# A change to a kernel

A Trainium2 kernel in Tile. Each change is traced through the code before it is run; then its result is given, and at the end why.

## The inputs

From the reference program:

~~~python
D_MODEL = 2048
BATCH = 1
SEQ = 256
DEPTH = 2
N_MIXERS = 2
N_CONV_LAYERS = (DEPTH + 1) // 2
N_GLA_LAYERS = DEPTH // 2
CONV_WIDTH = 31
GLA_HEADS = 4
GLA_DK = D_MODEL // 2
GLA_DV = D_MODEL
GLA_HEAD_K = GLA_DK // GLA_HEADS
GLA_HEAD_V = GLA_DV // GLA_HEADS
GLA_GATE_RANK = 16
GLA_GATE_TAU = 16.0
GLA_CHUNK = 64
GLA_IN_WIDTH = 2 * GLA_DK + 2 * GLA_DV + GLA_GATE_RANK
D_FF = -(-8 * D_MODEL // (3 * 256)) * 256
N_MOD = 6
EPS = 1e-6
kernel_name = "hybrid_conformerconv_gla_sandwich_adaln"
_drawn_inputs = setup_inputs
def setup_inputs(seed: int = 0) -> dict:
    key = jax.random.key(seed)
    ks = iter(jax.random.split(key, 32))
    D = D_MODEL
    def nrm(shape, scale):
        return jax.random.normal(next(ks), shape, jnp.float32) * scale
    def gain(shape):
        return 1.0 + nrm(shape, 0.02)
    return {
        "x": nrm((BATCH, SEQ, D), 1.0),
        "c": nrm((BATCH, D), 1.0),
        "w_ada": nrm((DEPTH, D, N_MOD * D), D ** -0.5),
        "b_ada": nrm((DEPTH, N_MOD * D), 0.02),
        "pre_mix_g": gain((DEPTH, D)),
        "post_mix_g": gain((DEPTH, D)),
        "pre_ffn_g": gain((DEPTH, D)),
        "post_ffn_g": gain((DEPTH, D)),
        "conv_w_pw1": nrm((N_CONV_LAYERS, D, 2 * D), D ** -0.5),
        "conv_b_pw1": nrm((N_CONV_LAYERS, 2 * D), 0.02),
        "conv_w_dw": nrm((N_CONV_LAYERS, CONV_WIDTH, D), CONV_WIDTH ** -0.5),
        "conv_b_dw": nrm((N_CONV_LAYERS, D), 0.02),
        "conv_ln_g": gain((N_CONV_LAYERS, D)),
        "conv_ln_b": nrm((N_CONV_LAYERS, D), 0.02),
        "conv_w_pw2": nrm((N_CONV_LAYERS, D, D), D ** -0.5),
        "conv_b_pw2": nrm((N_CONV_LAYERS, D), 0.02),
        "gla_w_in": nrm((N_GLA_LAYERS, D, GLA_IN_WIDTH), D ** -0.5),
        "gla_w_gate_up": nrm((N_GLA_LAYERS, GLA_GATE_RANK, GLA_DK), GLA_GATE_RANK ** -0.5),
        "gla_b_gate": nrm((N_GLA_LAYERS, GLA_DK), 0.02),
        "gla_norm_g": gain((N_GLA_LAYERS, GLA_DV)),
        "gla_w_out": nrm((N_GLA_LAYERS, GLA_DV, D), GLA_DV ** -0.5),
        "ffn_w_in": nrm((DEPTH, D, 2 * D_FF), D ** -0.5),
        "ffn_w_out": nrm((DEPTH, D_FF, D), D_FF ** -0.5),
    }
def setup_inputs(seed=0):
    import zlib
    import numpy as np
    out = dict(_drawn_inputs(seed))
    spreads = {}
    factors = {'post_mix_g': 3.116,
     'post_ffn_g': 3.977,
     'conv_b_pw1': 4.207,
     'conv_ln_g': 3.003,
     'gla_b_gate': 8.0,
     'gla_norm_g': 179.471,
     'conv_ln_b': 4.084,
     'conv_b_pw2': 2.7}
    for name, (base, spread) in spreads.items():
        noise = np.random.default_rng([zlib.crc32(name.encode()), seed]).standard_normal(out[name].shape)
        drawn = base * np.exp(spread * noise) if base else spread * noise
        out[name] = __import__('jax').numpy.asarray(drawn.astype(out[name].dtype))
    for name, factor in factors.items():
        out[name] = (out[name] * factor).astype(out[name].dtype)
    return out
~~~

## The kernel

This version passes the check below. Lines that stand in the diff are not repeated here, as marked.

~~~python
from contextlib import ExitStack
import concourse.bass as bass
import concourse.tile as tile
from concourse import mybir
from concourse._compat import with_exitstack
F32 = mybir.dt.float32
F32R = mybir.dt.float32r
I8 = mybir.dt.int8
AF = mybir.ActivationFunctionType
ALU = mybir.AluOpType
PSUM = bass.MemoryType.PSUM
P = 128
D = 2048
KD = D // P
T = 256
FF = 5632
KF = FF // P
KH = KF // 2
WIDTH = 31
PAD = WIDTH - 1
HEADS = 4
DK = 1024
KK = DK // P
RANK = 16
EPS = 1e-6
# ... lines 26 to 32 stand in the diff
PW1_OBS = [ob for i in range(KD) for ob in (i, KD + i)]
AQK_OBS = [2 * KK] + [ob for h in range(HEADS) for ob in (2 * h, 2 * h + 1, KK + 2 * h, KK + 2 * h + 1)]
def ffn_in_obs(half):
# ... lines 36 to 42 stand in the diff
    "wo": block_order(list(range(KD)), KD, 0),
}
for _l in range(2):
    ORDERS[f"in{_l}0"] = block_order(ffn_in_obs(0), KD, GROUP)
    ORDERS[f"in{_l}1"] = block_order(ffn_in_obs(1), KD, 0)
    for _h in range(2):
        ORDERS[f"out{_l}{_h}"] = block_order(list(range(KD)), KH, 0)
def spread(main, extra):
    out, done = [], 0
    for i, m in enumerate(main):
        out.append(m)
        want = (i + 1) * len(extra) // len(main)
        out.extend(extra[done:want])
        done = want
    return out
def tile_order():
    def w(name):
# ... lines 60 to 67 stand in the diff
    return order
COLS = {}
_at = 0
# ... lines 71 to 77 stand in the diff
NCOLS = _at
@with_exitstack
def trunk(ctx: ExitStack, tc: tile.TileContext, a: dict, out: bass.AP):
    nc = tc.nc
    const = ctx.enter_context(tc.tile_pool(name="const", bufs=1))
    rawp = ctx.enter_context(tc.tile_pool(name="rawp", bufs=5))
    hip = ctx.enter_context(tc.tile_pool(name="hip", bufs=4))
    lop = ctx.enter_context(tc.tile_pool(name="lop", bufs=4))
    tmp = ctx.enter_context(tc.tile_pool(name="tmp", bufs=2))
    ps = ctx.enter_context(tc.tile_pool(name="ps", bufs=4, space=PSUM))
# ... lines 88 to 101 stand in the diff
        return par[:, COLS[name][0] + i : COLS[name][0] + i + n]
    ones = const.tile([P, P], F32, tag="ones", name="ones")
    nc.vector.memset(ones, 1.0)
    mean_w = const.tile([P, P], F32, tag="mean_w", name="mean_w")
    nc.vector.memset(mean_w, 1.0 / D)
    inv_d = mean_w[:, 0:1]
    inv_e = const.tile([P, 1], F32, tag="inv_e", name="inv_e")
    nc.vector.memset(inv_e, HEADS / D)
    mhalf = const.tile([P, 2], F32, tag="mhalf", name="mhalf")
    nc.vector.memset(mhalf, -0.5)
    mod = const.tile([P, 2 * 6 * KD], F32, tag="mod", name="mod")
    der = const.tile([P, 8, KD], F32, tag="der", name="der")
# ... lines 114 to 153 stand in the diff
            lo = lop.tile([P, HALF * P], F32R, tag="lo", name=f"lo{state['emitted']}")
            nc.scalar.copy(hi, part)
            eng.tensor_tensor(out=lo, in0=part, in1=hi.bitcast(F32), op=ALU.subtract)
            halves[state["emitted"]] = (hi, lo)
            state["emitted"] += 1
    def pump(upto):
        while state["emitted"] <= upto and state["next"] < len(order):
            pump_one()
    def next_half():
# ... lines 163 to 168 stand in the diff
        for idx, (ob, k) in enumerate(ORDERS[name]):
            if idx % HALF == 0:
                w_hi, w_lo = next_half()
            if ob not in live:
                live[ob] = [ps.tile([P, 512], F32, tag="mm", name=f"{name}_{ob}")[:, :T], 0]
            acc, n = live[ob]
            s = slice((idx % HALF) * P, (idx % HALF + 1) * P)
            x_hi, x_lo = act(k)
            nc.tensor.matmul(acc, w_hi[:, s], x_hi, start=n == 0, stop=False)
            nc.tensor.matmul(acc, w_hi[:, s], x_lo, start=False, stop=False)
            nc.tensor.matmul(acc, w_lo[:, s], x_hi, start=False, stop=n == kts - 1)
            live[ob][1] = n + 1
            if n == kts - 1:
                live.pop(ob)
                on_done(ob, acc)
                if step is not None:
                    step()
    def h_act(k):
        return h_hi[:, k, :], h_lo[:, k, :]
    def sum_sq(ssp, sq, w, first, last):
        for t in range(2):
            nc.tensor.matmul(
                ssp[:, t : t + 1], sq[:, t * P : (t + 1) * P], w,
                start=first and t == 0, stop=last, skip_group_check=True,
# ... lines 193 to 254 stand in the diff
            nc.vector.memset(u[:, :PAD], 0.0)
        mean = ps2.tile([P, 512], F32, tag="rb", name="mean")[:, :T]
        first = {}
        def conv_done(ob, acc):
            if ob < KD:
                first[ob] = acc
                return
            b = ob - KD
            xa = first.pop(b)
            sg = cv.tile([P, T], F32, tag="sg", name=f"sg{b}", bufs=2)
            nc.scalar.activation(out=sg, in_=acc, func=AF.Sigmoid, bias=col("conv_b_pw1", ob))
            u = up[b % 3]
            nc.vector.scalar_tensor_tensor(
                out=u[:, PAD:], in0=xa, scalar=col("conv_b_pw1", b), in1=sg, op0=ALU.add, op1=ALU.mult
# ... lines 269 to 275 stand in the diff
                        out=o, in0=u[:, w : w + T], scalar1=cw, scalar2=col("conv_b_dw", b), op0=ALU.mult, op1=ALU.add
                    )
                elif w == 1:
                    nc.vector.tensor_scalar(out=o, in0=u[:, w : w + T], scalar1=cw, scalar2=None, op0=ALU.mult)
                else:
# ... lines 281 to 287 stand in the diff
        product("pw1", KD, h_act, conv_done)
        ssl = new_ss("ssl")
        for k in range(KD):
            nc.vector.tensor_tensor(out=uc[:, k, :], in0=uc[:, k, :], in1=mean, op=ALU.subtract)
            sq = new_sq(f"l_sq{k}")
            nc.scalar.square(sq, uc[:, k, :])
# ... lines 294 to 330 stand in the diff
                    i = ob - KF
                    g = gates.pop(i)
# ... lines 333 to 357 stand in the diff
        nc.vector.memset(sc0, 0.0)
        nc.vector.memset(sc1, 0.0)
        vt = y.rearrange("p (t k) n -> p t (k n)", t=2)
        with tc.tile_pool(name="scores", bufs=1) as sp:
            wgu = sp.tile([RANK, DK], F32, tag="wgu", name="wgu")
            nc.sync.dma_start(out=wgu, in_=a["wgu"])
            at = sp.tile([P, T], F32, tag="at", name="at")
            bc = sp.tile([P, KK, T], F32, tag="bc", name="bc")
            gm = y[:, :KK, :]
            keep = sp.tile([P, T], F32, tag="keep", name="keep")
            nc.vector.memset(keep, 1.0)
            work = []
            def gates():
                nc.scalar.preload_act_table_set("natural_log_exp_and_others")
                for j in range(KK):
                    z = ps2.tile([P, 512], F32, tag="acc", name=f"z{j}", bufs=2)[:, :T]
                    nc.tensor.matmul(z, wgu[:, j * P : (j + 1) * P], at[:RANK, :], start=True, stop=True)
                    bg = col("gla_b_gate", j)
                    nc.scalar.activation(out=bc[:, j, :], in_=z, func=AF.Abs, bias=bg)
                    nc.vector.tensor_scalar(
                        out=gm[:, j, :], in0=z, scalar1=bg, scalar2=0.0, op0=ALU.add, op1=ALU.min
                    )
                nc.scalar.activation(out=bc, in_=bc, func=AF.Exp, scale=-1.0)
                nc.scalar.activation(out=bc, in_=bc, func=AF.Ln, bias=1.0)
                nc.vector.tensor_tensor(out=gm, in0=gm, in1=bc, op=ALU.subtract)
                for j in range(KK):
                    nc.vector.tensor_tensor_scan(
                        out=bc[:, j, :], data0=keep, data1=gm[:, j, :], initial=0.0, op0=ALU.mult, op1=ALU.add
                    )
            qk = {}
            def level(h, s):
                q, k = qk[h]
                n = 2 * T // (2 * s)
                src = bc[:, 2 * h : 2 * h + 2, :].rearrange("p k (m s) -> p (k m) s", s=2 * s)
                e = sp.tile([P, 2, T], F32, tag="e", name=f"e{h}_{s}", bufs=3)
                ev = e.rearrange("p k (m s) -> p (k m) s", s=2 * s)
                nc.vector.tensor_tensor(
                    out=ev, in0=src, in1=src[:, :, s - 1 : s].to_broadcast([P, n, 2 * s]), op=ALU.subtract
                )
                for w, sgn, m in ((slice(0, s), -1.0, k), (slice(s, 2 * s), 1.0, q)):
                    nc.scalar.activation(out=ev[:, :, w], in_=ev[:, :, w], func=AF.Exp, scale=sgn / 16.0)
                    mv = m.rearrange("p k (m s) -> p (k m) s", s=2 * s)
                    nc.vector.tensor_tensor(out=ev[:, :, w], in0=ev[:, :, w], in1=mv[:, :, w], op=ALU.mult)
                sps = ps2.tile([P, 512], F32, tag="acc", name=f"s{h}_{s}", bufs=2)
                if s == P:
                    for j in range(2):
                        nc.tensor.matmul(sps[:, :P], e[:, j, :P], e[:, j, P:], start=j == 0, stop=j == 1)
                    nc.scalar.copy(sc0[:, h, P:], sps[:, :P])
                    return
                merge(h, sps, e, e, {64: 0, 32: 1, 16: 2, 8: 3, 4: 4, 2: 5, 1: 6}[s])
            def merge(h, sps, lhs, rhs, m):
                for t in range(2):
                    c = slice(t * P, (t + 1) * P)
                    for j in range(2):
                        nc.tensor.matmul(sps[:, c], lhs[:, j, c], rhs[:, j, c], start=j == 0, stop=j == 1)
                nc.vector.copy_predicated(sc0[:, h, :P], masks[:, m, :], sps[:, :P])
                nc.vector.copy_predicated(sc1[:, h, :], masks[:, m, :], sps[:, P:T])
            def diagonal(h):
                q, k = qk[h]
                sps = ps2.tile([P, 512], F32, tag="acc", name=f"s{h}_0", bufs=2)
                merge(h, sps, k, q, 7)
            def aqk_done(ob, acc):
                if ob == 2 * KK:
                    nc.scalar.copy(at[:RANK, :], acc[:RANK, :])
                    gates()
                    return
                h = (ob % KK) // 2
                if h not in qk:
                    qk[h] = [
                        sp.tile([P, 2, T], F32, tag=tag, name=f"{tag}{h}", bufs=HEADS) for tag in ("q", "k")
                    ]
                which = ob // KK
                nc.scalar.activation(
                    out=qk[h][which][:, ob % 2, :], in_=acc, func=AF.Copy, scale=1.0 if which else 0.0625
                )
                if which and ob % 2:
                    work.extend((h, s) for s in (128, 64, 32, 16, 8, 4, 2, 1, 0))
            def step(n=1):
                for _ in range(n):
                    if work:
                        h, s = work.pop(0)
                        if s:
                            level(h, s)
                        else:
                            diagonal(h)
            product("aqk", KD, h_act, aqk_done, step)
            accs = {}
            for idx, (ob, k) in enumerate(ORDERS["v"]):
                if idx % HALF == 0:
                    w_hi, w_lo = next_half()
                if ob % 4:
                    continue
                g = ob // 4
                if k == 0:
                    accs = [ps.tile([P, 512], F32, tag="mm", name=f"v{g}_{t}") for t in range(2)]
                s = slice((idx % HALF) * P, (idx % HALF + 4) * P)
                for t in range(2):
                    c = slice(t * P, (t + 1) * P)
                    nc.tensor.matmul(accs[t], h_hi[:, k, c], w_hi[:, s], start=k == 0, stop=False)
                    nc.tensor.matmul(accs[t], h_hi[:, k, c], w_lo[:, s], start=False, stop=False)
                    nc.tensor.matmul(accs[t], h_lo[:, k, c], w_hi[:, s], start=False, stop=k == KD - 1)
                if k == KD - 1:
                    for t in range(2):
                        nc.scalar.copy(vt[:, t, g * 512 : (g + 1) * 512], accs[t])
                if k % 2:
                    step()
            step(len(work))
        with tc.tile_pool(name="og", bufs=1) as op:
            o_hi = op.tile([P, KD, T], F32R, tag="o_hi", name="o_hi")
            o_lo = op.tile([P, KD, T], F32R, tag="o_lo", name="o_lo")
# ... lines 468 to 474 stand in the diff
                    nc.tensor.matmul(po, vt[:, 0, e], sc0[:, h, :], start=True, stop=False)
# ... lines 476 to 510 stand in the diff
    from concourse.bass_utils import run_bass_kernel_spmd
    f = {k: np.asarray(v) for k, v in inputs.items()}
    def tiles(w, name):
        seq = np.array(ORDERS[name])
        k, n = w.shape
        blocks = w.reshape(k // P, P, n // P, P)[seq[:, 1], :, seq[:, 0], :]
        t = blocks.reshape(len(seq) // TILE, TILE, P, P).transpose(0, 2, 1, 3)
        return np.ascontiguousarray(t).reshape(len(seq) // TILE, P, TILE * P)
    def columns(v):
        return v.reshape(-1, P).T
# ... lines 521 to 534 stand in the diff
        m[:, n, :] = (i > j) & ((i // (2 * s)) == (j // (2 * s))) & ((i // s) != (j // s))
    m[:, 7, :] = i == j
    arr["masks"] = m
    arr["ident"] = np.eye(P, dtype=np.float32)
    arr["pw1"] = tiles(f["conv_w_pw1"][0], "pw1")
    arr["pw2"] = tiles(f["conv_w_pw2"][0], "pw2")
    w_in = f["gla_w_in"][0]
    aqk = np.zeros((D, 2 * DK + P), w_in.dtype)
    aqk[:, : 2 * DK] = w_in[:, : 2 * DK]
    aqk[:, 2 * DK : 2 * DK + RANK] = w_in[:, 2 * DK + 2 * D :]
    arr["aqk"] = tiles(aqk, "aqk")
    arr["v"] = tiles(w_in[:, 2 * DK : 2 * DK + D], "v")
    arr["r"] = tiles(w_in[:, 2 * DK + D : 2 * DK + 2 * D], "r")
    arr["wo"] = tiles(f["gla_w_out"][0], "wo")
    arr["wgu"] = np.ascontiguousarray(f["gla_w_gate_up"][0])
    for l in range(2):
        for h in range(2):
            arr[f"in{l}{h}"] = tiles(f["ffn_w_in"][l], f"in{l}{h}")
            arr[f"out{l}{h}"] = tiles(f["ffn_w_out"][l][h * KH * P : (h + 1) * KH * P], f"out{l}{h}")
    nc = bacc.Bacc("TRN2", target_bir_lowering=False, num_devices=1)
    arrays, aps = {}, {}
    for name, v in arr.items():
        arrays[f"in_{name}_dram"] = v
        aps[name] = nc.dram_tensor(f"in_{name}_dram", v.shape, mybir.dt.from_np(v.dtype), kind="ExternalInput").ap()
    out = nc.dram_tensor("out_0_dram", (P, KD, T), F32, kind="ExternalOutput").ap()
    with tile.TileContext(nc) as tc:
        trunk(tc, aps, out)
    res = run_bass_kernel_spmd(nc, [arrays], core_ids=[0])
    got = np.asarray(res.results[0]["out_0_dram"])
    return np.ascontiguousarray(got.transpose(2, 1, 0).reshape(1, T, D))
~~~

## The check

Each version is built for the chip and then run in the instruction-level simulator with its race detector on. The run must end, and the outputs must be finite and agree with the reference within bounds. A version can fail by a data race, a semaphore race, a deadlock, NaN or inf, wrong values, a read of memory that it has not written, or a refusal by the build. The simulator fills memory that was never written with NaN and refuses most reads of bytes that still belong to an earlier tile. Tile gives a tile its slot at its first write; tiles of one tag take their slots in the order in which the code first writes them, while other ready work may be reordered; a deadlock over slots is found when the kernel is built.

## Change 1, to the kernel above

~~~diff
--- before.py
+++ after.py
@@ -26,7 +26,9 @@
 GROUP = 4
 TILE = 16
 HALF = 8
+POOL_TILES = 4
 SH1, SC1, GT1, SH2, SC2, GT2 = range(6)
+PE_CHUNKS = (GT1, SC2, SH2)
 def block_order(obs, kt, group):
     head, rest = obs[:group], obs[group:]
     return [(ob, k) for k in range(kt) for ob in head] + [(ob, k) for ob in rest for k in range(kt)]
@@ -36,7 +38,7 @@
     return [ob for i in range(half * KH, (half + 1) * KH) for ob in (i, KF + i)]
 ORDERS = {
     "pw1": block_order(PW1_OBS, KD, GROUP),
-    "pw2": block_order(list(range(KD)), KD, 0),
+    "pw2": block_order(list(range(KD)), KD, GROUP),
     "aqk": block_order(AQK_OBS, KD, GROUP),
     "v": [(4 * g + j, k) for g in range(4) for k in range(KD) for j in range(4)],
     "r": block_order(list(range(KD)), KD, 0),
@@ -60,8 +62,18 @@
         return [("w", name, i) for i in range(len(ORDERS[name]) // TILE)]
     def ada(layer, *chunks):
         return [("ada", layer, c * KD + i) for c in chunks for i in range(KD)]
-    order = ada(0, SC1, SH1) + w("pw1") + ada(0, GT1) + w("pw2") + ada(0, SC2, SH2)
-    order += spread(w("in00") + w("out00") + w("in01") + w("out01"), ada(0, GT2) + ada(1, SC1, SH1, GT1))
+    def adap(*chunks):
+        return [("adap", PE_CHUNKS.index(c), k) for c in chunks for k in range(KD)]
+    pw1, pw2 = w("pw1"), w("pw2")
+    late = adap(*PE_CHUNKS)
+    order = ada(0, SC1)
+    order[2:2] = [("par", 0, 0)]
+    order[4:4] = [("x", 0, 0)]
+    order += spread(ada(0, SH1), pw1[:GROUP])
+    order += spread(pw1[GROUP:], late[:28]) + late[28:36]
+    order += spread(pw2, late[36:])
+    ffn0 = w("in00") + w("out00") + w("in01") + w("out01")
+    order += spread(ffn0, ada(0, GT2) + ada(1, SC1, SH1, GT1) + [("masks", 0, 0)])
     order += w("aqk") + w("v")
     order += spread(w("r") + w("wo"), ada(1, SC2, SH2))
     order += spread(w("in10") + w("out10") + w("in11") + w("out11"), ada(1, GT2))
@@ -71,7 +83,7 @@
 for _name, _n in [
     ("pre_mix_g", 2 * KD), ("post_mix_g", 2 * KD), ("pre_ffn_g", 2 * KD), ("post_ffn_g", 2 * KD),
     ("conv_b_pw1", 2 * KD), ("conv_b_dw", KD), ("conv_ln_g", KD), ("conv_ln_b", KD), ("conv_b_pw2", KD),
-    ("gla_norm_g", KD), ("gla_b_gate", KK), ("b_ada", 2 * 6 * KD), ("conv_w_dw", KD * WIDTH),
+    ("gla_norm_g", KD), ("gla_b_gate", KK), ("b_ada", 2 * 6 * KD),
 ]:
     COLS[_name] = (_at, _n)
     _at += _n
@@ -88,14 +100,15 @@
     ps2 = ctx.enter_context(tc.tile_pool(name="ps2", bufs=1, space=PSUM))
     cb = const.tile([P, D], F32, tag="cb", name="cb")
     nc.sync.dma_start(out=cb, in_=a["c"].to_broadcast([P, D]))
-    x = const.tile([P, KD, T], F32, tag="x", name="x")
-    nc.sync.dma_start(out=x, in_=a["x"])
-    par = const.tile([P, NCOLS], F32, tag="par", name="par")
-    nc.sync.dma_start(out=par, in_=a["par"])
-    masks = const.tile([P, 8, P], I8, tag="masks", name="masks")
+    cc = const.tile([P, KD], F32, tag="cc", name="cc")
+    nc.sync.dma_start(out=cc, in_=a["ccol"])
     ident = const.tile([P, P], F32, tag="ident", name="ident")
     nc.sync.dma_start(out=ident, in_=a["ident"])
+    x = const.tile([P, KD, T], F32, tag="x", name="x")
+    par = const.tile([P, NCOLS], F32, tag="par", name="par")
+    masks = const.tile([P, 8, P], I8, tag="masks", name="masks")
     nc.scalar.activation(out=cb, in_=cb, func=AF.Silu)
+    nc.scalar.activation(out=cc, in_=cc, func=AF.Silu)
     def col(name, i):
         return par[:, COLS[name][0] + i : COLS[name][0] + i + 1]
     def cols(name, i, n):
@@ -114,40 +127,99 @@
     h_hi = const.tile([P, KD, T], F32R, tag="h_hi", name="h_hi")
     h_lo = const.tile([P, KD, T], F32R, tag="h_lo", name="h_lo")
     y = const.tile([P, KD, T], F32, tag="y", name="y")
-    masks_f = y[:, :4, :].rearrange("p k t -> p (k t)").rearrange("p (m n) -> p m n", m=8)
-    nc.sync.dma_start(out=masks_f, in_=a["masks"])
-    nc.vector.tensor_copy(masks, masks_f)
+    s_y = const.tile([P, T], F32, tag="s_y", name="s_y")
+    s_z = const.tile([P, T], F32, tag="s_z", name="s_z")
+    s_xz = const.tile([P, T], F32, tag="s_xz", name="s_xz")
+    s_xx = const.tile([P, T], F32, tag="s_xx", name="s_xx")
     order = tile_order()
     ahead = 3
     state = {"next": 0, "emitted": 0, "used": 0}
     halves = {}
+    waiting = []
     def modcol(layer, n, k=1):
         at = layer * 6 * KD + n
         return mod[:, at : at + k]
-    def gained(layer, chunk, name):
-        kind = {SC1: 0, GT1: 1, SC2: 2, GT2: 3}[chunk]
-        return der[:, layer * 4 + kind, :], cols(name, layer * KD, KD)
+    def chunk_done(layer, chunk):
+        m = modcol(layer, chunk * KD, KD)
+        kinds = {SC1: (0, "pre_mix_g"), GT1: (1, "post_mix_g"), SC2: (2, "pre_ffn_g"), GT2: (3, "post_ffn_g")}
+        if chunk in kinds:
+            kind, g = kinds[chunk]
+            nc.vector.scalar_tensor_tensor(
+                out=der[:, layer * 4 + kind, :], in0=m, scalar=1.0 if kind in (0, 2) else 0.0,
+                in1=cols(g, layer * KD, KD), op0=ALU.add, op1=ALU.mult,
+            )
+    rows = {}
+    def ada_rows(raw, n, k):
+        if k == 0:
+            rows[n] = ps2.tile([P, 512], F32, tag="ss", name=f"ada{n}")
+        for j in range(4):
+            nc.tensor.matmul(
+                rows[n][32 * j : 32 * j + 1, :], cc[:, k : k + 1], raw[:, j * 512 : (j + 1) * 512],
+                start=k == 0, stop=k == KD - 1,
+            )
+        if k < KD - 1:
+            return
+        got = rows.pop(n)
+        flat = rawp.tile([P, TILE * P], F32, tag="raw", name=f"flat{n}")
+        for j in range(4):
+            r = slice(32 * j, 32 * j + 1)
+            if j % 2:
+                nc.vector.tensor_copy(flat[r, :512], got[r, :])
+            else:
+                nc.scalar.copy(flat[r, :512], got[r, :])
+        pc = ps2.tile([P, 512], F32, tag="ss", name=f"adac{n}")
+        for b in range(KD):
+            r = 32 * (b // 4)
+            nc.tensor.matmul(
+                pc[:, b : b + 1], flat[r : r + 1, (b % 4) * P : (b % 4 + 1) * P], ones[r : r + 1, 0:1],
+                start=True, stop=True,
+            )
+        chunk = PE_CHUNKS[n]
+        nc.vector.tensor_tensor(
+            out=modcol(0, chunk * KD, KD), in0=pc[:, :KD], in1=cols("b_ada", chunk * KD, KD), op=ALU.add
+        )
+        chunk_done(0, chunk)
+    def run_waiting(upto):
+        while waiting and waiting[0][0] <= upto:
+            waiting.pop(0)[1]()
     def pump_one():
         kind, name, i = order[state["next"]]
         state["next"] += 1
+        if kind == "x":
+            nc.sync.dma_start(out=x, in_=a["x"])
+            return
+        if kind == "par":
+            nc.sync.dma_start(out=par, in_=a["par"])
+            return
         raw = rawp.tile([P, TILE * P], F32, tag="raw", name=f"raw{state['next']}")
+        if kind == "masks":
+            mv = raw[:, : 8 * P].rearrange("p (m n) -> p m n", m=8)
+            nc.sync.dma_start(out=mv, in_=a["masks"])
+            nc.vector.tensor_copy(masks, mv)
+            return
+        if kind == "adap":
+            nc.sync.dma_start(out=raw, in_=a["w_ada_d"][name, i])
+            waiting.append((state["emitted"], lambda: ada_rows(raw, name, i)))
+            return
         if kind == "ada":
             nc.sync.dma_start(out=raw, in_=a["w_ada"][name, i])
             nc.vector.scalar_tensor_tensor(
                 out=raw, in0=raw, scalar=1.0, in1=cb, op0=ALU.mult, op1=ALU.mult, accum_out=modcol(name, i)
             )
-            if i % KD == KD - 1:
-                chunk = i // KD
-                m = modcol(name, chunk * KD, KD)
-                nc.vector.tensor_tensor(out=m, in0=m, in1=cols("b_ada", name * 6 * KD + chunk * KD, KD), op=ALU.add)
-                gains = {SC1: "pre_mix_g", GT1: "post_mix_g", SC2: "pre_ffn_g", GT2: "post_ffn_g"}
-                if chunk in gains:
-                    d, g = gained(name, chunk, gains[chunk])
-                    plus = 1.0 if chunk in (SC1, SC2) else 0.0
-                    nc.vector.scalar_tensor_tensor(out=d, in0=m, scalar=plus, in1=g, op0=ALU.add, op1=ALU.mult)
+            if i % KD == KD - 1 or (name, i // KD) == (0, SH1):
+                first = i if i // KD == SH1 and name == 0 else i - KD + 1
+                m = modcol(name, first, i + 1 - first)
+                nc.vector.tensor_tensor(
+                    out=m, in0=m, in1=cols("b_ada", name * 6 * KD + first, i + 1 - first), op=ALU.add
+                )
+                if i % KD == KD - 1:
+                    chunk_done(name, i // KD)
+            if (name, i // KD) == (0, SH1):
+                modulate(i % KD, rbx, 0, 0, SH1)
             return
         nc.sync.dma_start(out=raw, in_=a[name][i])
-        eng = nc.gpsimd if name in ("pw1", "pw2") else nc.vector
+        on_pool = name in ("pw1", "pw2") or (name in ("in00", "in10", "aqk") and i < POOL_TILES)
+        eng = nc.gpsimd if on_pool else nc.vector
         for j in range(2):
             part = raw[:, j * HALF * P : (j + 1) * HALF * P]
             hi = hip.tile([P, HALF * P], F32R, tag="hi", name=f"hi{state['emitted']}")
@@ -163,6 +235,7 @@
         i = state["used"]
         state["used"] += 1
         pump(i + ahead)
+        run_waiting(i)
         return halves.pop(i)
     def product(name, kts, act, on_done, step=None):
         live = {}
@@ -193,62 +266,99 @@
             )
     def new_ss(name):
         return ps2.tile([P, 512], F32, tag="ss", name=name)[:, :2]
-    def rstd(ssp, name):
-        r0 = tmp.tile([P, 2], F32, tag="r0", name=f"{name}_r0")
-        nc.vector.tensor_scalar(out=r0, in0=ssp, scalar1=EPS, scalar2=None, op0=ALU.add)
-        r1 = tmp.tile([P, 2], F32, tag="r1", name=f"{name}_r1")
-        nc.gpsimd.tensor_tensor(out=r1, in0=r0, in1=mhalf, op=ALU.pow)
-        dg = tmp.tile([P, 2, P], F32, tag="dg", name=f"{name}_dg")
-        nc.vector.tensor_tensor(
-            out=dg,
-            in0=ident.unsqueeze(1).to_broadcast([P, 2, P]),
-            in1=r1.unsqueeze(2).to_broadcast([P, 2, P]),
-            op=ALU.mult,
-        )
-        rb = ps2.tile([P, 512], F32, tag="rb", name=f"{name}_rb")[:, :T]
+    def power(src, name):
+        r = tmp.tile([P, 2], F32, tag="r1", name=f"{name}_r1", bufs=4)
+        nc.gpsimd.tensor_tensor(out=r, in0=src, in1=mhalf, op=ALU.pow)
+        return r
+    def spread_tokens(rs, name):
+        n = len(rs)
+        dg = tmp.tile([P, 2 * n, P], F32, tag="dg", name=f"{name}_dg", bufs=1)
+        for j, r in enumerate(rs):
+            nc.vector.tensor_tensor(
+                out=dg[:, 2 * j : 2 * j + 2, :],
+                in0=ident.unsqueeze(1).to_broadcast([P, 2, P]),
+                in1=r.unsqueeze(2).to_broadcast([P, 2, P]),
+                op=ALU.mult,
+            )
+        rb = ps2.tile([P, 512], F32, tag="rb", name=f"{name}_rb")[:, : n * T]
         nc.tensor.matmul(rb, ones, dg.rearrange("p a b -> p (a b)"), start=True, stop=True)
         return rb
+    def rstd(ssp, name):
+        r0 = tmp.tile([P, 2], F32, tag="r0", name=f"{name}_r0", bufs=4)
+        nc.vector.tensor_scalar(out=r0, in0=ssp, scalar1=EPS, scalar2=None, op0=ALU.add)
+        return spread_tokens([power(r0, name)], name)
     def new_sq(name):
         return tmp.tile([P, T], F32, tag="sq", name=name, bufs=3)
     def split(src, hi, lo):
         nc.scalar.copy(hi, src)
         nc.vector.tensor_tensor(out=lo, in0=src, in1=hi.bitcast(F32), op=ALU.subtract)
-    def modulated(rb, layer, kind, chunk):
+    def modulate(k, rb, layer, kind, chunk):
+        t = tmp.tile([P, T], F32, tag="t", name=f"mt{layer}{kind}{k}", bufs=4)
+        sh = modcol(layer, chunk * KD + k)
+        nc.vector.scalar_tensor_tensor(
+            out=t, in0=x[:, k, :], scalar=der[:, layer * 4 + kind, k : k + 1], in1=rb, op0=ALU.mult, op1=ALU.mult
+        )
+        nc.scalar.activation(out=h_hi[:, k, :], in_=t, func=AF.Identity, bias=sh)
+        nc.vector.scalar_tensor_tensor(
+            out=h_lo[:, k, :], in0=t, scalar=sh, in1=h_hi[:, k, :].bitcast(F32), op0=ALU.add, op1=ALU.subtract
+        )
+    def grow(total, term, first):
+        if first:
+            nc.vector.tensor_copy(total, term)
+        else:
+            nc.vector.tensor_tensor(out=total, in0=total, in1=term, op=ALU.add)
+    def square_into(total, src, name, first, **kw):
+        if first:
+            nc.scalar.activation(out=total, in_=src, func=AF.Square, **kw)
+            return
+        sq = new_sq(name)
+        nc.scalar.activation(out=sq, in_=src, func=AF.Square, **kw)
+        nc.vector.tensor_tensor(out=total, in0=total, in1=sq, op=ALU.add)
+    def gather(ob, name):
+        z = y[:, ob, :]
+        square_into(s_z, z, f"{name}_z{ob}", ob == 0)
+        if ob == 0:
+            nc.vector.tensor_tensor(out=s_xz, in0=z, in1=x[:, ob, :], op=ALU.mult)
+        else:
+            t = tmp.tile([P, T], F32, tag="t", name=f"{name}_xz{ob}", bufs=4)
+            nc.vector.tensor_tensor(out=t, in0=z, in1=x[:, ob, :], op=ALU.mult)
+            nc.vector.tensor_tensor(out=s_xz, in0=s_xz, in1=t, op=ALU.add)
+        square_into(s_xx, x[:, ob, :], f"{name}_x{ob}", ob == 0)
+    def junction(name, layer, kind, chunk):
+        mm = ps2.tile([P, 512], F32, tag="ss", name=f"{name}_m")[:, :8]
+        for j, s in enumerate((s_xx, s_y, s_z, s_xz)):
+            sum_sq(mm[:, 2 * j : 2 * j + 2], s, inv_d, j == 0, True)
+        m = tmp.tile([P, 8], F32, tag="m", name=f"{name}_ms", bufs=1)
+        nc.vector.tensor_copy(m, mm)
+        r0 = tmp.tile([P, 2], F32, tag="r0", name=f"{name}_r0", bufs=4)
+        nc.vector.tensor_scalar(out=r0, in0=m[:, 2:4], scalar1=EPS, scalar2=None, op0=ALU.add)
+        ry = power(r0, f"{name}y")
+        e = tmp.tile([P, 2], F32, tag="r0", name=f"{name}_e", bufs=4)
+        nc.vector.tensor_tensor(out=e, in0=m[:, 4:6], in1=ry, op=ALU.mult)
+        nc.vector.scalar_tensor_tensor(out=e, in0=m[:, 6:8], scalar=2.0, in1=e, op0=ALU.mult, op1=ALU.add)
+        nc.vector.tensor_tensor(out=e, in0=e, in1=ry, op=ALU.mult)
+        nc.vector.tensor_tensor(out=e, in0=e, in1=m[:, 0:2], op=ALU.add)
+        nc.vector.tensor_scalar(out=e, in0=e, scalar1=0.0, scalar2=EPS, op0=ALU.max, op1=ALU.add)
+        rx = power(e, f"{name}x")
+        both = spread_tokens([ry, rx], name)
+        pump(state["used"])
         for k in range(KD):
-            t = tmp.tile([P, T], F32, tag="t", name=f"mt{layer}{kind}{k}", bufs=3)
-            sh = modcol(layer, chunk * KD + k)
-            nc.vector.scalar_tensor_tensor(
-                out=t, in0=x[:, k, :], scalar=der[:, layer * 4 + kind, k : k + 1], in1=rb, op0=ALU.mult, op1=ALU.mult
-            )
-            nc.scalar.activation(out=h_hi[:, k, :], in_=t, func=AF.Identity, bias=sh)
-            nc.vector.scalar_tensor_tensor(
-                out=h_lo[:, k, :], in0=t, scalar=sh, in1=h_hi[:, k, :].bitcast(F32), op0=ALU.add, op1=ALU.subtract
-            )
-    def update(rb, layer, kind, name, last):
-        ssp = None if last else new_ss(name)
-        for k in range(KD):
-            t = tmp.tile([P, T], F32, tag="t", name=f"{name}_t{k}", bufs=3)
-            nc.vector.scalar_tensor_tensor(
-                out=t, in0=y[:, k, :], scalar=der[:, layer * 4 + kind, k : k + 1], in1=rb, op0=ALU.mult, op1=ALU.mult
-            )
-            nc.vector.tensor_tensor(out=x[:, k, :], in0=x[:, k, :], in1=t, op=ALU.add)
-            if last:
-                if k % 4 == 3:
-                    nc.sync.dma_start(out=out[:, k - 3 : k + 1, :], in_=x[:, k - 3 : k + 1, :])
-            else:
-                sq = new_sq(f"{name}_sq{k}")
-                nc.scalar.square(sq, x[:, k, :])
-                sum_sq(ssp, sq, inv_d, k == 0, k == KD - 1)
-        return ssp
+            nc.vector.tensor_tensor(out=y[:, k, :], in0=y[:, k, :], in1=both[:, :T], op=ALU.mult)
+            nc.vector.tensor_tensor(out=x[:, k, :], in0=x[:, k, :], in1=y[:, k, :], op=ALU.add)
+            modulate(k, both[:, T:], layer, kind, chunk)
+    ssx = None
+    pump(-1)
+    while order[state["next"]][0] != "w" and order[state["next"]] != ("ada", 0, SH1 * KD):
+        pump_one()
     ssx = new_ss("ssx")
     for k in range(KD):
         sq = new_sq(f"x_sq{k}")
         nc.scalar.square(sq, x[:, k, :])
         sum_sq(ssx, sq, inv_d, k == 0, k == KD - 1)
     rbx = rstd(ssx, "nx")
-    pump(0)
-    modulated(rbx, 0, 0, SH1)
     with tc.tile_pool(name="conv", bufs=1) as cv:
+        dw = cv.tile([P, KD, WIDTH], F32, tag="dw", name="dw")
+        nc.sync.dma_start(out=dw, in_=a["dw"])
         uc = cv.tile([P, KD, T], F32, tag="uc", name="uc")
         up = [cv.tile([P, PAD + T], F32, tag=f"up{i}", name=f"up{i}") for i in range(3)]
         for u in up:
@@ -269,7 +379,7 @@
             )
             ca = ps2.tile([P, 512], F32, tag="acc", name=f"ca{b}", bufs=2)
             for w in range(WIDTH):
-                cw = col("conv_w_dw", b * WIDTH + w)
+                cw = dw[:, b, w : w + 1]
                 o = ca[:, (w % 2) * T : (w % 2 + 1) * T]
                 if w == 0:
                     nc.vector.tensor_scalar(
@@ -281,7 +391,7 @@
                     nc.vector.scalar_tensor_tensor(
                         out=o, in0=u[:, w : w + T], scalar=cw, in1=o, op0=ALU.mult, op1=ALU.add
                     )
-            half = tmp.tile([P, T], F32, tag="t", name=f"cs{b}", bufs=3)
+            half = tmp.tile([P, T], F32, tag="t", name=f"cs{b}", bufs=4)
             nc.scalar.copy(half, ca[:, T:])
             nc.vector.tensor_tensor(out=uc[:, b, :], in0=ca[:, :T], in1=half, op=ALU.add)
             nc.tensor.matmul(mean, mean_w, uc[:, b, :], start=b == 0, stop=b == KD - 1)
@@ -294,37 +404,29 @@
             sum_sq(ssl, sq, inv_d, k == 0, k == KD - 1)
         rbl = rstd(ssl, "nl")
         for k in range(KD):
-            t = tmp.tile([P, T], F32, tag="t", name=f"lt{k}", bufs=3)
+            t = tmp.tile([P, T], F32, tag="t", name=f"lt{k}", bufs=4)
             nc.vector.scalar_tensor_tensor(
                 out=t, in0=uc[:, k, :], scalar=col("conv_ln_g", k), in1=rbl, op0=ALU.mult, op1=ALU.mult
             )
             nc.scalar.activation(out=t, in_=t, func=AF.Silu, bias=col("conv_ln_b", k))
             split(t, h_hi[:, k, :], h_lo[:, k, :])
-        ssy = new_ss("ssy0")
         def pw2_done(ob, acc):
-            sq = new_sq(f"p_sq{ob}")
-            nc.scalar.activation(out=sq, in_=acc, func=AF.Square, bias=col("conv_b_pw2", ob))
+            b = col("conv_b_pw2", ob)
             nc.vector.tensor_scalar(
-                out=y[:, ob, :], in0=acc, scalar1=col("conv_b_pw2", ob), scalar2=None, op0=ALU.add
-            )
-            sum_sq(ssy, sq, inv_d, ob == 0, ob == KD - 1)
+                out=y[:, ob, :], in0=acc, scalar1=b, scalar2=der[:, 1, ob : ob + 1], op0=ALU.add, op1=ALU.mult
+            )
+            square_into(s_y, acc, f"p_y{ob}", ob == 0, bias=b)
+            gather(ob, "p")
         product("pw2", KD, h_act, pw2_done)
-    def mix_to_ffn(ssy, layer):
-        rb = rstd(ssy, f"my{layer}")
-        ss = update(rb, layer, 1, f"mu{layer}", False)
-        rb2 = rstd(ss, f"mx{layer}")
-        pump(state["used"])
-        modulated(rb2, layer, 2, SH2)
     def ffn(layer):
         with tc.tile_pool(name=f"ffn{layer}", bufs=1) as fp:
             m_hi = fp.tile([P, KH, T], F32R, tag="m_hi", name=f"m_hi{layer}")
             m_lo = fp.tile([P, KH, T], F32R, tag="m_lo", name=f"m_lo{layer}")
-            ssy = None
             for half in range(2):
                 gates = {}
                 def in_done(ob, acc):
                     if ob < KF:
-                        g = fp.tile([P, T], F32, tag="g", name=f"g{layer}{ob}", bufs=2)
+                        g = tmp.tile([P, T], F32, tag="t", name=f"g{layer}{ob}", bufs=4)
                         nc.scalar.activation(out=g, in_=acc, func=AF.Silu)
                         gates[ob] = g
                         return
@@ -333,25 +435,20 @@
                     nc.vector.tensor_tensor(out=g, in0=acc, in1=g, op=ALU.mult)
                     split(g, m_hi[:, i - half * KH, :], m_lo[:, i - half * KH, :])
                 product(f"in{layer}{half}", KD, h_act, in_done)
-                if half == 1:
-                    ssy = new_ss(f"ssf{layer}")
                 def out_done(ob, acc):
+                    yo = y[:, ob, :]
                     if half == 0:
-                        nc.scalar.copy(y[:, ob, :], acc)
+                        nc.scalar.copy(yo, acc)
                         return
-                    nc.vector.tensor_tensor(out=y[:, ob, :], in0=acc, in1=y[:, ob, :], op=ALU.add)
-                    sq = new_sq(f"f_sq{layer}{ob}")
-                    nc.scalar.square(sq, y[:, ob, :])
-                    sum_sq(ssy, sq, inv_d, ob == 0, ob == KD - 1)
+                    nc.vector.tensor_tensor(out=yo, in0=acc, in1=yo, op=ALU.add)
+                    square_into(s_y, yo, f"f_y{layer}{ob}", ob == 0)
+                    nc.scalar.activation(out=yo, in_=yo, func=AF.Copy, scale=der[:, 4 * layer + 3, ob : ob + 1])
+                    if layer == 0:
+                        gather(ob, f"f{layer}")
                 product(f"out{layer}{half}", KH, lambda k: (m_hi[:, k, :], m_lo[:, k, :]), out_done)
-        return ssy
-    mix_to_ffn(ssy, 0)
-    ssf = ffn(0)
-    rb = rstd(ssf, "fy0")
-    ss = update(rb, 0, 3, "fu0", False)
-    rb2 = rstd(ss, "fx0")
-    pump(state["used"])
-    modulated(rb2, 1, 0, SH1)
+    junction("j0", 0, 2, SH2)
+    ffn(0)
+    junction("j1", 1, 0, SH1)
     with tc.tile_pool(name="gla", bufs=1) as gp:
         sc0 = gp.tile([P, HEADS, T], F32, tag="sc0", name="sc0")
         sc1 = gp.tile([P, HEADS, P], F32, tag="sc1", name="sc1")
@@ -468,7 +565,7 @@
             on = {}
             def attend(h):
                 ssp = new_ss(f"sso{h}")
-                o = op.tile([P, 4, T], F32, tag="o", name=f"o{h}", bufs=2)
+                o = [op.tile([P, T], F32, tag="o", name=f"o{h}{j}", bufs=6) for j in range(4)]
                 for j in range(4):
                     e = slice((4 * h + j) * P, (4 * h + j + 1) * P)
                     po = ps2.tile([P, 512], F32, tag="acc", name=f"po{h}{j}", bufs=2)[:, :T]
@@ -476,35 +573,42 @@
                     nc.tensor.matmul(po[:, P:], vt[:, 1, e], sc1[:, h, :], start=False, stop=True)
                     sq = new_sq(f"o_sq{h}{j}")
                     nc.scalar.square(sq, po)
-                    nc.vector.tensor_copy(o[:, j, :], po)
+                    nc.vector.tensor_copy(o[j], po)
                     sum_sq(ssp, sq, inv_e, j == 0, j == 3)
                 rbo = rstd(ssp, f"no{h}")
                 for j in range(4):
                     nc.vector.scalar_tensor_tensor(
-                        out=o[:, j, :], in0=o[:, j, :], scalar=col("gla_norm_g", 4 * h + j), in1=rbo,
+                        out=o[j], in0=o[j], scalar=col("gla_norm_g", 4 * h + j), in1=rbo,
                         op0=ALU.mult, op1=ALU.mult,
                     )
                 on[h] = o
             def r_done(ob, acc):
-                sr = tmp.tile([P, T], F32, tag="t", name=f"sr{ob}", bufs=3)
+                sr = tmp.tile([P, T], F32, tag="t", name=f"sr{ob}", bufs=4)
                 nc.scalar.activation(out=sr, in_=acc, func=AF.Silu)
-                nc.vector.tensor_tensor(out=sr, in0=sr, in1=on[ob // 4][:, ob % 4, :], op=ALU.mult)
+                nc.vector.tensor_tensor(out=sr, in0=sr, in1=on[ob // 4][ob % 4], op=ALU.mult)
                 split(sr, o_hi[:, ob, :], o_lo[:, ob, :])
                 if ob % 4 == 1 and ob // 4 + 1 < HEADS:
                     attend(ob // 4 + 1)
             attend(0)
             product("r", KD, h_act, r_done)
-            ssy = new_ss("ssy1")
             def wo_done(ob, acc):
-                sq = new_sq(f"w_sq{ob}")
-                nc.scalar.square(sq, acc)
-                nc.vector.tensor_copy(y[:, ob, :], acc)
-                sum_sq(ssy, sq, inv_d, ob == 0, ob == KD - 1)
+                nc.scalar.activation(out=y[:, ob, :], in_=acc, func=AF.Copy, scale=der[:, 5, ob : ob + 1])
+                square_into(s_y, acc, f"w_y{ob}", ob == 0)
+                gather(ob, "w")
             product("wo", KD, lambda k: (o_hi[:, k, :], o_lo[:, k, :]), wo_done)
-    mix_to_ffn(ssy, 1)
-    ssf = ffn(1)
-    rb = rstd(ssf, "fy1")
-    update(rb, 1, 3, "fu1", True)
+    junction("j2", 1, 2, SH2)
+    ffn(1)
+    ss = new_ss("ss_end")
+    sum_sq(ss, s_y, inv_d, True, True)
+    rb = rstd(ss, "end")
+    rs = tmp.tile([P, T], F32, tag="t", name="end_rs", bufs=4)
+    nc.scalar.copy(rs, rb)
+    for eng, by, blocks in ((nc.vector, rb, range(0, 10)), (nc.gpsimd, rs, range(10, KD))):
+        for k in blocks:
+            eng.tensor_tensor(out=y[:, k, :], in0=y[:, k, :], in1=by, op=ALU.mult)
+            eng.tensor_tensor(out=x[:, k, :], in0=x[:, k, :], in1=y[:, k, :], op=ALU.add)
+            if k % 2:
+                nc.sync.dma_start(out=out[:, k - 1 : k + 1, :], in_=x[:, k - 1 : k + 1, :])
 def kernel(**inputs):
     import numpy as np
     import concourse.bacc as bacc
@@ -521,14 +625,14 @@
     arr = {}
     arr["x"] = np.ascontiguousarray(f["x"][0].T.reshape(KD, P, T).transpose(1, 0, 2))
     arr["c"] = f["c"].reshape(1, D)
+    arr["ccol"] = np.ascontiguousarray(f["c"].reshape(KD, P).T)
+    arr["w_ada_d"] = np.stack([f["w_ada"][0][:, c * D : (c + 1) * D].reshape(KD, P, D) for c in PE_CHUNKS])
     arr["w_ada"] = np.ascontiguousarray(f["w_ada"].transpose(0, 2, 1)).reshape(2, 6 * KD, P, D)
     par = np.empty((P, NCOLS), f["x"].dtype)
     for name, (at, n) in COLS.items():
-        if name == "conv_w_dw":
-            par[:, at : at + n] = f[name][0].reshape(WIDTH, KD, P).transpose(2, 1, 0).reshape(P, n)
-        else:
-            par[:, at : at + n] = columns(f[name])
+        par[:, at : at + n] = columns(f[name])
     arr["par"] = par
+    arr["dw"] = np.ascontiguousarray(f["conv_w_dw"][0].reshape(WIDTH, KD, P).transpose(2, 1, 0))
     i, j = np.meshgrid(np.arange(P), np.arange(P))
     m = np.zeros((P, 8, P), np.float32)
     for n, s in enumerate((64, 32, 16, 8, 4, 2, 1)):
~~~

### Trace

1. Hunks in order.
 - Constants: `POOL_TILES`, `PE_CHUNKS = (GT1, SC2, SH2)`. "pw2" now has a grouped head.
 - `tile_order`: new kinds "par", "x", "masks", "adap".
 - `COLS`: `conv_w_dw` leaves `par`. `cc` is added, and the loads of x, par and masks move.
 - `s_y`, `s_z`, `s_xz`, `s_xx`, `waiting`, `chunk_done`, `ada_rows` (ps2 tag "ss", rawp tag "raw"), `run_waiting`, `pump_one`, `next_half`.
 - `rstd` is split up; `modulate`, `gather` and `junction` are new, replacing `update` and `modulated`.
 - Conv: `dw` tile. `pw2_done`, `in_done`, `out_done`, `attend`, `wo_done` and the tail change. Host adds `ccol`, `w_ada_d`, `dw`.

2. Start of the stream. `ada(0, SC1)` is ("ada",0,16..31), with par inserted at place 2 and x at place 4. `pump(-1)` tests 0 <= -1 and does nothing. The while loop then runs to ("ada",0,0), because `SH1 * KD` is 0. So x, par and all of SC1 are traced before the squares of x. `chunk_done(0, SC1)` reads `pre_mix_g` after par is loaded. This closes.

3. Does h exist before pw1 reads it? `spread(ada(0, SH1), pw1[:GROUP])` gives ada 0..3, pw1[0], ada 4..7, pw1[1], and so on. Tile pw1[0] has 16 blocks, four obs for each k, so k = 0..3. Its two halves are preceded by `modulate` 0..3. The last, pw1[3], needs k = 12..15, preceded by ada 12..15. `rbx` is defined before the product. Its "rb" slot is wanted next by `mean`, first written in `conv_done` after k = 15 of the head. Closed.

4. `ada_rows` operands: `cc[:, k:k+1]` is [128,1], and the raw slice is [128,512] fp32. The output is one row at partition 0, 32, 64 or 96, a whole bank wide. The groups lie in four quadrants of one bank, and a `start` clears only its own quadrant (the Trainium skill, "PSUM — Partial Sum Buffer"). `flat` rows are written at the same partitions they are read from. Legal.

5. The second stage: `pc[:, b:b+1]` takes `flat[r:r+1, ...]` with r = 32*(b//4). At b = 3 the K=1 operand starts at partition 0, at b = 4 at partition 32, and both outputs go to the same bank and all four quadrants. The same skill page says that two TensorE writes from different row tiles of one tiling mode into one bank and quadrant collide, with silently wrong sums at 1-2 columns. Only queue order separates b = 3 from b = 4. This is a possible PSUM conflict. It depends on whether the two matmuls overlap and on whether the check models row tiles, so it stays open as a risk.

6. Slots of "ss" around ssl. pw1 is 512 blocks, 32 tiles, halves 0..63. At i = 61, `pump(64)` meets emitted = 64 and pumps late[28:36], each put in `waiting` with 64, then pw2[0]. They run at i = 64, after ssl in the code. So `rows[1]` (k = 0..11 done) still holds the one "ss" slot when ssl wants it. Is this a cycle? Matmuls k = 12..15 need only `cc` and raws late28..31, which fit in five slots, so they may be reordered ahead.

7. `flat1` needs a "raw" slot after late32..35, pw2[0] and pw2[1]. Late32..35 hold four slots until `rows[2]` starts. The fifth passes through pw2[0], pw2[1], then `flat1`. Halves 64..67 need hi/lo slots of 60..63, which pw1 frees. `flat1` then frees `rows[1]`, ssl proceeds, then adac1, then `rows[2]`. No cycle appears.

8. Who writes each chunk before its first read? GT1 is adap chunk 0, all within late[:28] during pw1; `pw2_done` reads `der[:, 1, ...]` later. Good. SC2 finishes with late31, run at i = 64, before `junction("j0", 0, 2, SH2)`. Good.

9. SH2 is chunk 2, late32..47. `spread(pw2, late[36:])` has 16 mains and 12 extras. After pw2[14], want = 15*12//16 = 11. After pw2[15], want = 12. So late47, chunk 2 with k = 15, stands after pw2[15].

10. Its count: pw2 is 256 blocks, 16 tiles, halves 64..95. After pw2[15], emitted = 96. At i = 93, `pump(96)` pumps late47, and `waiting.append((state["emitted"], ...))` stores 96. Then in00[0] takes emitted to 98.

11. Is it run in pw2? `run_waiting(i)` requires `waiting[0][0] <= upto`. The last i of pw2 is 95, and 96 <= 95 is false. The next caller is `next_half`, at i = 96, inside `ffn(0)`.

12. Between them stands `junction("j0", 0, 2, SH2)`. It calls `pump(state["used"])`, that is `pump(96)` with emitted 98, which does nothing and never calls `run_waiting`. Then `modulate(k, both[:, T:], 0, 2, SH2)` for k = 0..15 takes `sh = modcol(0, 48 + k)` as activation bias and as vector scalar.

13. Does anything else write mod columns 48..63? ("ada",0,...) exists for SC1, SH1 and GT2 only. Columns 48..63 are written only by the `tensor_tensor` at the end of `ada_rows` for n = 2, traced after the reads. The `mod` tile is followed by `der` and then, in the hunk, `h_hi`, with no memset. The reads come earlier in the program, so the later write is ordered behind them as write-after-read. Every schedule reads unwritten bytes.

14. Could the build stop first on "ss"? `mm` of j0 follows `rows[2]` in the tag. `rows[2]` needs late47's matmuls and `flat2`. `flat2` follows in00[0] and in00[1] in "raw", whose halves 96..99 need hi/lo slots of 92..95, freed by pw2. None of these needs `mm`; adac2 comes after `mm`. No cycle.

15. Remaining places. `junction` computes mean(x²) + 2r·mean(xz) + r²·mean(z²), with m columns 0:2 s_xx, 2:4 s_y, 4:6 s_z, 6:8 s_xz: consistent. Its `start` is only on the first matmul of the bank, and later columns overwrite cleared bits. `both` is 512 fp32, one bank. The GpSimd tail uses `rs`, an SBUF copy, not PSUM. `o` needs at most six live of tag "o": head h+1 starts after ob%4 == 1 has read two of four, so 2 + 4 = 6. `dw` matches its host layout. All close.

16. Ranking: the bias read of mod columns 48..63 in j0 is certain on every schedule. The row-tile conflict in `pc` lies earlier in time but is only possible. The forecast is a read of never-written memory, at the first `modulate` of j0.

Verdict before the run: it reads memory that it has not written, or goes out of bounds (chance of passing: 5 in 100).

### Result

The version failed with a data race.

~~~text
PsumBankConflict: PSUM bank conflict (core 0): PE WRITE(adac0_2064) and the earlier PE WRITE(adac0_2064) both use PSUM bank 4, partitions 0-31, and nothing orders them: the earlier instruction is PE instruction #1262 and engine PE is only synchronized with PE instructions through #1257. PSUM collision: two Tensor Engine matmuls from different row tiles (stationary operands at SBUF partitions 0 and 32, tiling mode 32x128) write the same PSUM bank quadrant (partitions 0-127 and 0-127) without ordering. The PE array runs different row tiles of one tiling mode concurrently; on trn2 this is NRT error 1004 (PSUM_COLLISION) at 4 or more fp32 columns per matmul and silently wrong sums at 1-2 columns.
Prior Instruction I-2068 :  PE Matmult out=[dt.float32@adac0_2064_set+3:[[512, 128], [1, 1]]] in=[dt.float32@ones_87_set:[[128, 1], [1, 1]], dt.float32@flat0_2059_set+384:[[2048, 1], [1, 128]]] start_tensor_calc=True stop_tensor_calc=True tile_size=(32, 128) tile_position=(0, 0) 
Current Instruction I-2069 :  PE Matmult out=[dt.float32@adac0_2064_set+4:[[512, 128], [1, 1]]] in=[dt.float32@ones_87_set+4096:[[128, 1], [1, 1]], dt.float32@flat0_2059_set+65536:[[2048, 1], [1, 128]]] start_tensor_calc=True stop_tensor_calc=True tile_size=(32, 128) tile_position=(32, 0) 
~~~

## Trying a fix

Step 5 found this fault: I-2068 is b = 3 and I-2069 b = 4 of `adac0`, with `flat0` and `ones` at partitions 0 and 32 but one bank and the same four quadrants. Operands of one row tile must supply the columns. Steps 9 to 13 hold too, so `late47` must run before `junction` reads SH2.

~~~diff
--- before.py
+++ after.py
@@ -162,4 +162,5 @@
         got = rows.pop(n)
         flat = rawp.tile([P, TILE * P], F32, tag="raw", name=f"flat{n}")
+        nc.vector.memset(flat[:, :512], 0.0)
         for j in range(4):
             r = slice(32 * j, 32 * j + 1)
@@ -172,5 +173,5 @@
             r = 32 * (b // 4)
             nc.tensor.matmul(
-                pc[:, b : b + 1], flat[r : r + 1, (b % 4) * P : (b % 4 + 1) * P], ones[r : r + 1, 0:1],
+                pc[:, b : b + 1], flat[:, (b % 4) * P : (b % 4 + 1) * P], ident[:, r : r + 1],
                 start=True, stop=True,
             )
@@ -326,4 +327,5 @@
         square_into(s_xx, x[:, ob, :], f"{name}_x{ob}", ob == 0)
     def junction(name, layer, kind, chunk):
+        run_waiting(state["used"])
         mm = ps2.tile([P, 512], F32, tag="ss", name=f"{name}_m")[:, :8]
         for j, s in enumerate((s_xx, s_y, s_z, s_xz)):
~~~

All 16 products now contract over 128 partitions, in one row tile; a column of `ident` selects row r and the memset keeps the other rows finite. In `junction`, `used` is 96, so late47's entry runs, and `flat2`, `adac2` and the SH2 add precede `mm`. No slot is added; `flat2` follows in00[0] and in00[1], which free themselves. The risks are a changed schedule around the single "ss" slot, and a value fault further on. Chance of passing: 77 in 100.

The patched version read memory that it had not written, or went out of bounds.

~~~text
RuntimeError: Attempt to read data for sbuf tensor der_96 (id: 17) accessed memory that's uninitialized
~~~

### A second try, on top of the first

The PSUM conflict is gone and a read of `der_96` that it hid now shows; the message names no column. By recount only block 7, GT2 of layer 1, is read too early. `spread` over in10, out10, in11 and out11 has 132 tiles and 16 extras, so the sixteenth extra stands after the last tile of out11, and only it leads to `chunk_done(1, GT2)`. The change makes `out_done` read `der[:, 4 * layer + 3, ob : ob + 1]` from ob = 0 of out11, while the removed `update` read it after the product. A repair has to finish the chunk before out11. Spreading it over the other three products does so in the order alone. Layer 0 needs nothing: its GT2 ends at tile 33, within in00. Blocks 1, 2, 4, 5 and 6 also end before their readers.

~~~diff
--- before.py
+++ after.py
@@ -77,5 +77,5 @@
     order += w("aqk") + w("v")
     order += spread(w("r") + w("wo"), ada(1, SC2, SH2))
-    order += spread(w("in10") + w("out10") + w("in11") + w("out11"), ada(1, GT2))
+    order += spread(w("in10") + w("out10") + w("in11"), ada(1, GT2)) + w("out11")
     return order
 COLS = {}
~~~

The sixteenth extra now stands after the last in11 tile. The pump looks three halves ahead, so it is traced with its bias add and `chunk_done` before out11's first matmul, hence before `out_done` reads block 7. Every tile keeps its place in the weight order and no space is added; 16 loads over 110 tiles instead of 132 hardly change slot pressure. What remains is a wrong value in the new closing arithmetic, whose layout and scales recount correctly. Chance of passing: 86 in 100.

The patched version passed the check.

The run confirms both later repairs together with the first; the patched version was not run on a chip. All three faults are cured. No run tested the `run_waiting` line alone. "Steps 9 to 13 hold too" is right about the fault, but step 12 has a wrong count, as the hindsight says. "must supply the columns" goes too far, since one bank per row tile would do. "before out11" likewise: before its first `out_done` suffices.

## Why change 1 failed

The deciding rule is the software duty on the Trainium skill's PSUM page: different row tiles of one tiling mode need synchronisation before they write one bank and quadrant. TensorE queue order does not suffice. Before the change every modulation column came from `accum_out` on the Vector engine, with no matmul.

The rule of the second fault is that a callback run per block needs its scale traced before the first block ends, not before the product ends. `update` ran after the product, which protected layer 1.

A chip would be harmed too by the first fault: the page measured silently wrong sums at 1-2 columns, and these matmuls write one. This kernel on a chip: not run.

The trace in hindsight. Step 5 found the exact pair but left it open, and step 16 ranked it "only possible". The PSUM page puts the duty on software, and the check includes a race detector. Nothing beyond queue order separates b = 3 from b = 4, so the conflict comes first, at n = 0.

The fault of steps 9-13 stands by the code, though no run showed it. The patched version lacks it: `run_waiting(state["used"])` at the top of `junction` admits the item stored at 96.

Step 15's "All close" missed the late `der` scale of layer 1, which the run of the first try stopped on. The patched version ends the spread before `w("out11")`.

Step 6 miscounts: late27 follows the last pw1 tile and is stored with 64, so k = 0..10 are done and five raws wait, exactly the five slots. Step 12 miscounts too: at i = 95, `pump(98)` emits in00[1], so emitted is 100 at `junction`, not 98. `pump(96)` still does nothing there, and the fault of those steps stands.

To carry over. When matmuls with K of 64 or less take operands from different start partitions, so that they run in different row tiles of one tiling mode, check that no two such row tiles write one PSUM bank and quadrant without a wait between them; queue order on TensorE does not count. When a scale moves from after a product into its per-block callback, recount where the stream finishes that scale.
